# A change to a kernel

A Trainium2 kernel in Tile for eight cores. Each change is traced through the code before it is run; then its result is given, and at the end why.

## The inputs

From the reference program:

~~~python
D_MODEL = 2048
BATCH = 1
SEQ = 128
DEPTH = 1
DEC_BATCH = 1
DEC_SEQ = 512
PAST_LEN = 128
GRID_W = 64
N_HEADS = 8
QK_NOPE_DIM = 128
ROPE_DIM = 64
V_DIM = 128
KV_RANK = 256
ATTN_W = N_HEADS * V_DIM
CONV_W = D_MODEL - ATTN_W
CONV_K = 3
Q_COLS = N_HEADS * (QK_NOPE_DIM + ROPE_DIM)
IN_COLS = Q_COLS + KV_RANK + ROPE_DIM + 3 * CONV_W
D_FF = -(-8 * D_MODEL // (3 * 256)) * 256
Q_BLOCK = 128
ROPE_THETA = 10000.0
EPS = 1e-6
kernel_name = "hybrid_mla_shortconv_diffusion_step"
_drawn_inputs = setup_float32
def setup_float32(seed: int = 0) -> dict:
    key = jax.random.key(0)
    ks = jax.random.split(key, 24)
    f32 = jnp.float32
    def nrm(k, shape, s=1.0):
        return jax.random.normal(k, shape, f32) * s
    def gain(k, shape):
        return 1.0 + 0.05 * jax.random.normal(k, shape, f32)
    return {
        'x_prompt': nrm(ks[0], (BATCH, SEQ, D_MODEL)),
        'x_sample': nrm(ks[1], (DEC_BATCH, DEC_SEQ, D_MODEL)),
        'cache_ckv': nrm(ks[2], (DEC_BATCH, DEPTH, PAST_LEN, KV_RANK)),
        'cache_krope': nrm(ks[3], (DEC_BATCH, DEPTH, PAST_LEN, ROPE_DIM)),
        'c': nrm(ks[4], (DEC_BATCH, D_MODEL)),
        'c_ctx': nrm(ks[5], (D_MODEL,)),
        'w_ada': nrm(ks[6], (DEPTH, D_MODEL, 6 * D_MODEL), 0.5 * D_MODEL ** -0.5),
        'b_ada': nrm(ks[7], (DEPTH, 6 * D_MODEL), 0.02),
        'g_norm1': gain(ks[8], (DEPTH, D_MODEL)),
        'w_in': nrm(ks[9], (DEPTH, D_MODEL, IN_COLS), D_MODEL ** -0.5),
        'g_kv': gain(ks[10], (DEPTH, KV_RANK)),
        'w_uk': nrm(ks[11], (DEPTH, KV_RANK, N_HEADS, QK_NOPE_DIM), KV_RANK ** -0.5),
        'w_uv': nrm(ks[12], (DEPTH, KV_RANK, N_HEADS, V_DIM), KV_RANK ** -0.5),
        'w_conv': nrm(ks[13], (DEPTH, CONV_K, CONV_W), CONV_K ** -0.5),
        'g_attn_out': gain(ks[14], (DEPTH, ATTN_W)),
        'g_conv_out': gain(ks[15], (DEPTH, CONV_W)),
        'w_out': nrm(ks[16], (DEPTH, D_MODEL, D_MODEL), D_MODEL ** -0.5),
        'g_norm2': gain(ks[17], (DEPTH, D_MODEL)),
        'w_gate_up': nrm(ks[18], (DEPTH, D_MODEL, 2 * D_FF), D_MODEL ** -0.5),
        'w_down': nrm(ks[19], (DEPTH, D_FF, D_MODEL), D_FF ** -0.5),
        'g_final': gain(ks[20], (D_MODEL,)),
    }
def setup_float32(seed=0):
    import zlib
    import numpy as np
    out = dict(_drawn_inputs(seed))
    spreads = {}
    factors = {'cache_krope': 3.351, 'g_attn_out': 5.654, 'g_conv_out': 5.62, 'g_norm2': 4.099}
    for name, (base, spread) in spreads.items():
        noise = np.random.default_rng([zlib.crc32(name.encode()), seed]).standard_normal(out[name].shape)
        drawn = base * np.exp(spread * noise) if base else spread * noise
        out[name] = __import__('jax').numpy.asarray(drawn.astype(out[name].dtype))
    for name, factor in factors.items():
        out[name] = (out[name] * factor).astype(out[name].dtype)
    return out
def setup_inputs():
    return {k: jnp.asarray(v).astype(jnp.bfloat16) for k, v in setup_float32(0).items()}
~~~

## The kernel

This version passes the check below. Parts that the changes do not touch are left out, as marked.

~~~python
import numpy as np
import ml_dtypes
from concourse import mybir
import concourse.bass as bass
BF = mybir.dt.bfloat16
F32 = mybir.dt.float32
AF = mybir.ActivationFunctionType
ALU = mybir.AluOpType
AX = mybir.AxisListType
EPS = 1e-6
ALL8 = ("core_a", "core_b", "hbm")
GROUPS = [list(range(8))]
SCALE = float((128 + 64) ** -0.5)
def input_shard_spec():
    return {
        "x_sample": (None, ALL8, None),
        "x_prompt": (None, ALL8, None),
        "g_norm1": (None, ALL8),
        "g_norm2": (None, ALL8),
        "g_attn_out": (None, ALL8),
        "g_conv_out": (None, ALL8),
        "w_conv": (None, None, ALL8),
# ... lines 23 to 27 left out
def _constants():
    bf = ml_dtypes.bfloat16
    ident = np.eye(128, dtype=np.float32)
# ... lines 31 to 47 left out
    cols = np.tile(np.arange(64, dtype=np.float32), 8)
# ... lines 49 to 57 left out
def kernel(tc, ins, outs):
    nc = tc.nc
    PE, ACT, DVE, PL, SP = nc.tensor, nc.scalar, nc.vector, nc.gpsimd, nc.sync
# ... lines 61 to 63 left out
    def dep(inst, after):
        tc.add_manual_dep(inst.ins, after.ins.name,
                          mybir.DependencyInfo(mybir.DependencyClass.Sync, mybir.DependencyReason.DATA),
                          reason="pace")
    with tc.sbuf_pool(name="sb", bufs=1) as pool, \
# ... lines 69 to 71 left out
        def at(name, shape, dt, off):
            return pool.tile(shape, dt, name=name, offset=off)
        def nbytes(shape, dt):
            n = 1
            for s in shape[1:]:
                n *= s
            n *= 4 if dt == F32 else 2
            return (n + 63) // 64 * 64
        class Region:
            def __init__(self, size):
                self.base = top[0]
                self.size = size
                top[0] += size
                self.cur = 0
            def reset(self):
                self.cur = 0
            def __call__(self, name, shape, dt):
                t = at(name, shape, dt, self.base + self.cur)
                self.cur += nbytes(shape, dt)
                assert self.cur <= self.size, (name, self.cur, self.size)
                return t
        def big():
            return psb.tile([128, 1024], F32, name="big")
        def small(shape, dt):
            return pss.tile(shape, dt, name="small")
        R1 = Region(47104)
        R1b = Region(32768)
        R2 = Region(46 * 1024)
        RM = Region(20480)
        RY = Region(20608)
        RP = Region(212800 - top[0])
        cb = RP("cb", [128, 624], BF)
        ident = cb[:, 0:128]
# ... lines 105 to 112 left out
        vecT = RP("vecT", [128, 21], F32)
# ... lines 114 to 118 left out
        modT = RP("modT", [128, 3, 2, 2], F32)
# ... lines 120 to 128 left out
        X2o = RP("X2o", [128, 5, 256], BF)
        Rn = RP("Rn", [128, 640], F32)
        rowc = RP("rowc", [1, 640], BF)
        rowa = RP("rowa", [1, 640], BF)
        rowy = RP("rowy", [1, 640], BF)
        rg_c = RP("rg_c", [8, 640], BF)
        rg_a = RP("rg_a", [8, 640], BF)
        rg_y = RP("rg_y", [8, 640], BF)
        crow = RP("crow", [32, 128], BF)
        cg = RP("cg", [128, 8, 2, 80], BF)
        yl = [RP(f"yl{m}", [128, 642], BF) for m in range(2)]
        sqt = RP("sqt", [128, 640], BF)
# ... lines 141 to 148 left out
        wq = R1("wq", [128, 16, 256], BF)
        adaX = [ada1[0], ada1[1], at("ada_2", [128, 16, 256], BF, R1.base + 24576), at("ada_5", [128, 16, 256], BF, R1.base + 24576 + 10240)]
        ckT = at("ckT", [128, 2, 640], BF, R1.base + 16384 + 4096)
        hown = R1("hown", [128, 16, 80], BF)
        wcv = [R1b(f"wcv{i}", [128, 16, 128], BF) for i in range(3)]
        hg = [R1b(f"hg{i}", [128, 8, 4, 80], BF) for i in range(4)]
        mc = RM("mc", [128, 8, 640], BF)
        ma = RM("ma", [128, 8, 640], BF)
# ... lines 157 to 171 left out
        V = R2("V", [128, 6, 128], BF)
# ... lines 173 to 175 left out
        P = [R2(f"P{i}", [128, 640], BF) for i in range(5)]
        PT = R2("PT", [128, 5, 512], BF)
        PTp = R2("PTp", [128, 128], BF)
        xTo = R2("xTo", [128, 16, 80], BF)
        oa = R2("oa", [128, 640], BF)
        cvr = R2("cvr", [128, 640], BF)
        cvs = R2("cvs", [128, 640], BF)
# ... lines 183 to 201 left out
        PL.memset(zp[:, 642:643], 0.0)
        def ada_src(a, k0, k1):
            return ins["w_ada"][0, k0 * 128:k1 * 128, bass.ds(pid * 256 + a * 2048, 256)].rearrange("(k p) n -> p k n", p=128)
        GN1, BAD, GN2, GAT, GCV, WCV = 0, 2, 14, 16, 17, 18
        for a in (1, 0):
            for h in range(2):
                SP.dma_start(out=ada1[a][:, 8 * h:8 * h + 8, :], in_=ada_src(a, 8 * h, 8 * h + 8))
            if a == 1:
                SP.dma_start(out=rowsA[0:2, :], in_=ins["g_norm1"][0].rearrange("(m p) -> m p", p=128))
                b6 = ins["b_ada"][0].rearrange("(a q) -> a q", a=6)
                for m in range(2):
                    SP.dma_start(out=rowsA[2 + 6 * m:8 + 6 * m, :], in_=b6[:, bass.ds(pid * 256 + m * 128, 128)])
        def w_in_src(c0, n, dyn, k0=0, k1=16):
            c = bass.ds(pid * dyn + c0, n) if dyn else slice(c0, c0 + n)
            return ins["w_in"][0, k0 * 128:k1 * 128, c].rearrange("(k p) n -> p k n", p=128)
        def ld_wq(h):
            return SP.dma_start(out=wq[:, 8 * h:8 * h + 8, :], in_=w_in_src(0, 256, 192, 8 * h, 8 * h + 8))
        ld_wq(0)
        def rsq(dst, src, tmp):
            n = src.shape[0]
            ACT.activation(tmp, src, AF.Ln, bias=eps_t[0:n, :])
            ACT.activation(dst, tmp, AF.Exp, scale=-0.5)
        def warm(n, cols=512):
            pw = small([128, 512], F32)
            for _ in range(n):
                PE.matmul(pw[:, 0:cols], lhsT=ident, rhs=cb[:, 0:cols], start=True, stop=True)
        ACT.activation(xhat[:], x_own[:], AF.Square, scale=float(2048 ** -0.5), accum_out=st[0:80, 0:1])
        rsq(st[0:80, 1:2], st[0:80, 0:1], st[0:80, 1:2])
        for h in range(2):
            px = small([128, 8, 80], BF)
            for k in range(8):
                PE.transpose(px[:, k, :], x_own[:, (8 * h + k) * 128:(8 * h + k + 1) * 128], ident[0:80, 0:80])
            DVE.tensor_copy(xTo[:, 8 * h:8 * h + 8, :], px[:])
        pt = small([128, 32], BF)
        PE.transpose(pt[:], crow[:], ident[0:32, 0:32])
        ACT.activation(sgc[:], pt[:], AF.Exp, scale=-1.0)
        DVE.tensor_scalar(xhat[:], x_own[:], st[0:80, 1:2], None, ALU.mult)
        DVE.tensor_scalar(sgc[:], sgc[:], 1.0, None, ALU.add)
        DVE.reciprocal(sgc[:], sgc[:])
        DVE.tensor_tensor(cT[:].rearrange("p g k -> p (g k)"), pt[:], sgc[:], ALU.mult)
        ACT.dma_start(out=rowsB[0:2, :], in_=ins["g_norm2"][0].rearrange("(m p) -> m p", p=128))
        ACT.dma_start(out=rowsB[2:3, :], in_=ins["g_attn_out"][:, :])
        ACT.dma_start(out=rowsB[3:4, :], in_=ins["g_conv_out"][:, :])
        ACT.dma_start(out=rowsB[4:7, :], in_=ins["w_conv"][0])
        warm(5)
        pm = big()
        pmv = pm[:].rearrange("p (m x) -> p m x", m=2)
        def ada_mm(a, h):
            for m in range(2):
                for k in range(8 * h, 8 * h + 8):
                    PE.matmul(pmv[:, m, 2 * a:2 * a + 2], lhsT=ada1[a][:, k, m * 128:(m + 1) * 128], rhs=cT[:, :, k],
                              start=(k == 0), stop=(k == 15))
        for h in range(2):
            px = small([128, 8, 80], BF)
            for k in range(8):
                PE.transpose(px[:, k, :], xhat[:, (8 * h + k) * 128:(8 * h + k + 1) * 128], ident[0:80, 0:80])
            DVE.tensor_copy(hown[:, 8 * h:8 * h + 8, :], px[:])
        ada_mm(1, 0)
        warm(1)
        ada_mm(1, 1)
        pt = small([128, 14], BF)
        PE.transpose(pt[:], rowsA[:], ident[0:14, 0:14])
        DVE.tensor_copy(vecT[:, 0:14], pt[:])
        warm(2)
        ada_mm(0, 0)
        warm(2)
        ada_mm(0, 1)
        def bcol(a):
            return vecT[:, BAD:BAD + 12].rearrange("p (m a) -> p m a", m=2)[:, :, a].unsqueeze(2).broadcast_to([128, 2, 2])
        DVE.tensor_tensor(blk[:, :, 0, :], pmv[:, :, 2:4], bcol(1), ALU.add)
        DVE.scalar_tensor_tensor(blk[:, :, 0, :], blk[:, :, 0, :], 1.0,
                                 vecT[:, GN1:GN1 + 2].unsqueeze(2).broadcast_to([128, 2, 2]), ALU.add, ALU.mult)
        blk_done = DVE.tensor_tensor(blk[:, :, 1, :], pmv[:, :, 0:2], bcol(0), ALU.add)
        cc_cm = tc.collective(
            replica_groups=GROUPS, sems=16,
            shared_outs=[modg[:]] + [t[:] for t in hg] + [xr[:], cg[:], mc[:], ma[:], rg_c[:], rg_a[:], rg_y[:], g2all[:], X2o[:]]
            + [t[:] for t in yg])
        cc = cc_cm.__enter__()
        sem = iter(cc.sems)
        def send(out, in_, **kw):
            s = next(sem)
            n = cc.remote_dma_broadcast_einops(out, in_, remote_sem=s, **kw)
            cc.wait_inc(s, n, acquire=[out])
        send(modg[:], blk[:].rearrange("p m a g -> p (m a g)"), repeat="R p x -> S p R x")
        mv = modg[:].rearrange("p r (m a g) -> p (r m) a g", m=2, a=2)
        mods = []
        for c in range(4):
            for g, lo, hi in ((1, 0, 64), (0, 64, 80)):
                k = 4 * c
                hv = hown[:, k:k + 2, lo:hi]
                DVE.tensor_tensor(hv, hv, mv[:, k:k + 2, 0, g].unsqueeze(2).broadcast_to([128, 2, hi - lo]), ALU.mult)
                last = DVE.tensor_tensor(hv, hv, mv[:, k:k + 2, 1, g].unsqueeze(2).broadcast_to([128, 2, hi - lo]), ALU.add)
                for k in range(4 * c + 2, 4 * c + 4):
                    ACT.activation(hown[:, k, lo:hi], hown[:, k, lo:hi], AF.Identity, bias=mv[:, k, 1, g:g + 1], scale=mv[:, k, 0, g:g + 1])
            mods.append(last)
            send(hg[c][:], hown[:, 4 * c:4 * c + 4, :], repeat="R p k t -> S p R k t")
        dep(ld_wq(1), mods[0])
        for h in range(2):
            dep(SP.dma_start(out=wckv[:, 8 * h:8 * h + 8, :], in_=w_in_src(1536, 320, 0, 8 * h, 8 * h + 8)), mods[3])
        for h in range(2):
            PL.tensor_copy(wq[:, 8 * h:8 * h + 8, 192:256], wckv[:, 8 * h:8 * h + 8, 256:320])
        def ld_conv(i, after=None):
            for h in range(2):
                d = SP.dma_start(out=wcv[i][:, 8 * h:8 * h + 8, :], in_=w_in_src(1856 + 1024 * i, 128, 128, 8 * h, 8 * h + 8))
                if after is not None:
                    dep(d, after)
        ld_conv(2)
        SP.dma_start(out=gkv[:], in_=ins["g_kv"][0:1, :].broadcast_to([80, 256]))
        SP.dma_start(out=cos_f[:], in_=cf_d[0:64, 0:1024])
        pt = small([128, 7], BF)
        PE.transpose(pt[:], rowsB[:], ident[0:7, 0:7])
        DVE.tensor_copy(vecT[:, 14:21], pt[:])
        def hs(k, prompt):
            t = hg[k // 4]
            return t[:, :, k % 4, 64:80] if prompt else t[:, :, k % 4, 0:64]
        def step(ps, w, c0, k):
            PE.matmul(ps[:, 0:512], lhsT=w[:, k, c0:c0 + 128], rhs=hs(k, 0), start=(k == 0), stop=(k == 15))
            return PE.matmul(ps[:, 512:640], lhsT=w[:, k, c0:c0 + 128], rhs=hs(k, 1), start=(k == 0), stop=(k == 15))
        def part(ps, w, k0, k1, c0=0):
            for k in range(k0, k1):
                last = step(ps, w, c0, k)
            return last
# ... lines 324 to 340 left out
        SP.dma_start(out=ckc[:], in_=ins["cache_ckv"][0, 0])
        SP.dma_start(out=krc[:], in_=ins["cache_krope"][0, 0])
        SP.dma_start(out=wuk[:], in_=ins["w_uk"][0, :, 0, :].rearrange("(k p) n -> p k n", p=128))
        SP.dma_start(out=wuv[:], in_=ins["w_uv"][0, :, 0, :].rearrange("(k p) n -> p k n", p=128))
# ... lines 345 to 375 left out
        def ld_ada(a, buf, after):
            for h in range(2):
                dep(SP.dma_start(out=adaX[buf][:, 8 * h:8 * h + 8, :], in_=ada_src(a, 8 * h, 8 * h + 8)), after)
        ld_ada(2, 0, u_end)
        ld_ada(4, 1, u_end)
        def scores(i):
            s = big()
            if i < 4:
                q0, segs = i * 128, ((0, 512), (512, 640))
            else:
                q0, segs = 512, ((640, 768),)
            o = segs[0][0]
            for a, b in segs:
                PE.matmul(s[:, a - o:b - o], lhsT=qn[:, q0:q0 + 128], rhs=kT[:, a:b], start=True, stop=False)
                PE.matmul(s[:, a - o:b - o], lhsT=qr[:, q0:q0 + 128], rhs=krT[:, a:b], start=False, stop=True)
            n = segs[-1][1] - o
            c = 8 + 4 * i
            DVE.reduce_max(st[:, c:c + 1], s[:, 0:n], axis=AX.X)
            DVE.tensor_scalar(st[:, c + 1:c + 2], st[:, c:c + 1], -SCALE, None, ALU.mult)
            ACT.activation(P[i][:, 0:n], s[:, 0:n], AF.Exp, bias=st[:, c + 1:c + 2], scale=SCALE, accum_out=st[:, c + 2:c + 3])
            DVE.reciprocal(st[:, c + 3:c + 4], st[:, c + 2:c + 3])
            DVE.tensor_scalar(P[i][:, 0:n], P[i][:, 0:n], st[:, c + 3:c + 4], None, ALU.mult)
        def transp(i):
            if i < 4:
                pp = small([128, 5, 128], BF)
                for t in range(5):
                    PE.transpose(pp[:, t, :], P[i][:, t * 128:(t + 1) * 128], ident)
                ACT.copy(PT[:, :, i * 128:(i + 1) * 128], pp[:])
            else:
                pp = small([128, 128], BF)
                PE.transpose(pp[:], P[4][:, 0:128], ident)
                ACT.copy(PTp[:], pp[:])
        pcg = big()
        g_mid = part(pcg, wcv[1], 0, 4)
        pc = small([128, 3, 128], BF)
        for r in range(2):
            PE.transpose(pc[:, r, :], ckc[:, r * 128:(r + 1) * 128], ident)
        PE.transpose(pc[0:64, 2, :], krc[:], ident)
        DVE.tensor_copy(ckcT[:], pc[:, 0:2, :])
        DVE.tensor_copy(krT[:, 512:640], pc[0:64, 2, :])
        pk = big()
        for r in range(2):
            PE.matmul(pk[:, 0:512], lhsT=wuk[:, r, :], rhs=ckT[:, r, 0:512], start=(r == 0), stop=(r == 1))
        for r in range(2):
            PE.matmul(pk[:, 512:640], lhsT=wuk[:, r, :], rhs=ckcT[:, r, :], start=(r == 0), stop=(r == 1))
        for r in range(2):
            PE.matmul(pk[:, 640:768], lhsT=wuk[:, r, :], rhs=ckT[:, r, 512:640], start=(r == 0), stop=(r == 1))
        ACT.copy(kT[:], pk[:, 0:768])
        part(pcg, wcv[1], 4, 10)
        pv = big()
        for i in range(6):
            for r in range(2):
                l = ckcT[:, r, :] if i == 4 else ckT[:, r, (0 if i < 4 else 512) + (i % 5) * 128:(0 if i < 4 else 512) + (i % 5) * 128 + 128]
                PE.matmul(pv[:, i * 128:(i + 1) * 128], lhsT=l, rhs=wuv[:, r, :], start=(r == 0), stop=(r == 1))
        ACT.copy(V[:].rearrange("p i d -> p (i d)"), pv[:, 0:768])
        scores(0)
        g_end = part(pcg, wcv[1], 10, 16)
        ld_ada(3, 2, g_mid)
        for h in range(2):
            dep(SP.dma_start(out=wo[:, 8 * h:8 * h + 8, :], in_=ins["w_out"][0, 1024 * h:1024 * h + 1024, :].rearrange("(k p) n -> p k n", p=128)), g_end)
        DVE.tensor_tensor(zp[:, 1:513], pcg[:, 0:512], us[:, 0:512], ALU.mult)
        DVE.tensor_tensor(zp[:, 514:642], pcg[:, 512:640], us[:, 512:640], ALU.mult)
        ACT.activation(yc[:], zp[:, 0:641], AF.Copy, scale=vecT[:, WCV:WCV + 1])
        DVE.scalar_tensor_tensor(yc[:], zp[:, 1:642], vecT[:, WCV + 1:WCV + 2], yc[:], ALU.mult, ALU.add)
        DVE.scalar_tensor_tensor(yc[:], zp[:, 2:643], vecT[:, WCV + 2:WCV + 3], yc[:], ALU.mult, ALU.add)
        def rowsum(row, sqs):
            pw = small([1, 512], F32)
            pw2 = small([1, 128], F32)
            for i, q in enumerate(sqs):
                PE.matmul(pw[:], lhsT=ones_c[:], rhs=q[:, 0:512], start=(i == 0), stop=(i == len(sqs) - 1))
                PE.matmul(pw2[:], lhsT=ones_c[:], rhs=q[:, 512:640], start=(i == 0), stop=(i == len(sqs) - 1))
            ACT.copy(row[:, 0:512], pw[:])
            return ACT.copy(row[:, 512:640], pw2[:])
        def ada_step(pm, n, k):
            for m in range(2):
                PE.matmul(pm[:, 512 * m:512 * m + 2], lhsT=adaX[n][:, k, m * 128:(m + 1) * 128], rhs=cT[:, :, k],
                          start=(k == 0), stop=(k == 15))
        def ada_fin(pm, n, a):
            return DVE.tensor_tensor(modT[:, n, :, :], pm[:].rearrange("p (m x) -> p m x", m=2)[:, :, 0:2], bcol(a), ALU.add)
        pbg = big()
        part(pbg, wcv[0], 0, 4)
        transp(0)
        scores(1)
        part(pbg, wcv[0], 4, 10)
        transp(1)
        scores(2)
        b_end = part(pbg, wcv[0], 10, 16)
        DVE.tensor_tensor(cvr[:, 0:512], pbg[:, 0:512], yc[:, 0:512], ALU.mult)
        DVE.tensor_tensor(cvr[:, 512:640], pbg[:, 512:640], yc[:, 513:641], ALU.mult)
        DVE.tensor_scalar(cvs[:], cvr[:], vecT[:, GCV:GCV + 1], None, ALU.mult)
        send(mc[:], cvs[:], repeat="R p t -> S p R t")
        scores(3)
        transp(2)
        scores(4)
        ACT.activation(sqt[:], cvr[:], AF.Square)
        pm = big()
        for k in range(16):
            ada_step(pm, 0, k)
            if k % 4 == 3:
                warm(1)
        ada_fin(pm, 0, 2)
        rowsum(rowc, [sqt])
        send(rg_c[:], rowc[:], repeat="R p t -> S (R p) t")
        transp(3)
        transp(4)
        pc = small([128, 2, 128], BF)
        for r in range(2):
            PE.transpose(pc[:, r, :], ckT[:, r, 512:640], ident)
        DVE.tensor_copy(cn_out[:], pc[:].rearrange("p r n -> p (r n)"))
        pc = small([128, 64], BF)
        PE.transpose(pc[:], krT[:, 640:768], ident[0:64, 0:64])
        DVE.tensor_copy(kn_out[:], pc[:])
        po = big()
        for t in range(5):
            PE.matmul(po[:, 0:512], lhsT=V[:, t, :], rhs=PT[:, t, :], start=(t == 0), stop=(t == 4))
        PE.matmul(po[:, 512:640], lhsT=V[:, 5, :], rhs=PTp[:], start=True, stop=True)
        oa_ev = DVE.tensor_scalar(oa[:], po[:, 0:640], vecT[:, GAT:GAT + 1], None, ALU.mult)
        send(ma[:], oa[:], repeat="R p t -> S p R t")
        ACT.activation(cvr[:], po[:, 0:640], AF.Square)
        R2.reset()
        Rb = R2("Rb", [128, 2, 640], F32)
        Tc = R2("Tc", [128, 2, 640], F32)
        Ty = R2("Ty", [128, 2, 640], F32)
        vv = R2("vv", [128, 640], F32)
        x2b = R2("x2b", [128, 2, 640], BF)
        X2t = R2("X2t", [128, 5, 256], BF)
        sqy = [R2(f"sqy{m}", [128, 640], BF) for m in range(2)]
        r2_ffn = R2.cur
        def rstd(dst, rg, ones):
            pb = big()
            PE.matmul(pb[:, 0:512], lhsT=ones[:], rhs=rg[:, 0:512], start=True, stop=True)
            PE.matmul(pb[:, 512:640], lhsT=ones[:], rhs=rg[:, 512:640], start=True, stop=True)
            rsq(dst, pb[:, 0:640], dst)
        def wout(ps, m, src, base, r0=0, r1=8):
            for r in range(r0, r1):
                w = wo[:, base + r, m * 128:(m + 1) * 128]
                PE.matmul(ps[:, 0:512], lhsT=w, rhs=src[:, r, 0:512], start=(r == 0), stop=(r == 7))
                PE.matmul(ps[:, 512:640], lhsT=w, rhs=src[:, r, 512:640], start=(r == 0), stop=(r == 7))
        groups = ((1, 0, 512), (0, 512, 640))
        def seg(ap, g):
            return ap.rearrange("p (r t) -> p r t", r=8)
        GR = [R2(f"GR{i}", [128, 640], F32) for i in range(2)]
        def conv_fin(m, pa):
            DVE.tensor_tensor(vv[:], pa[:, 0:640], Rb[:, 1, :], ALU.mult)
            for g, lo, hi in groups:
                xv = xr[:, m, :, 0:64] if g else xr[:, m, :, 64:80]
                DVE.scalar_tensor_tensor(seg(Tc[:, m, lo:hi], g), seg(vv[:, lo:hi], g), modT[:, 0, m, g:g + 1], xv, ALU.mult, ALU.add)
            for g, lo, hi in groups:
                DVE.tensor_scalar(Ty[:, m, lo:hi], Tc[:, m, lo:hi], modT[:, 1, m, g:g + 1], None, ALU.mult)
        def attn_fin(m, pa):
            DVE.tensor_tensor(vv[:], pa[:, 0:640], GR[1][:], ALU.mult)
            last = DVE.tensor_tensor(yl[m][:, 0:640], vv[:], Ty[:, m, :], ALU.add)
            send(yg[m][:], yl[m][:], repeat="R p t -> S p R t")
            DVE.tensor_tensor(vv[:], pa[:, 0:640], GR[0][:], ALU.mult)
            DVE.tensor_tensor(x2[:, m, :], vv[:], Tc[:, m, :], ALU.add)
            ACT.activation(sqy[m][:], x2[:, m, :], AF.Square)
            ACT.copy(x2b[:, m, :], x2[:, m, :])
            return last
        def gr_mk(m):
            for g, lo, hi in groups:
                ACT.activation(GR[0][:, lo:hi], Rb[:, 0, lo:hi], AF.Copy, scale=modT[:, 0, m, g:g + 1])
            for g, lo, hi in groups:
                ACT.activation(GR[1][:, lo:hi], GR[0][:, lo:hi], AF.Copy, scale=modT[:, 1, m, g:g + 1])
        pms = [psb.tile([128, 1024], F32, name="big") for _ in range(1)]
        pa = big()
        wout(pa, 0, mc, 8, 0, 3)
        rowsum(rowa, [cvr])
        send(rg_a[:], rowa[:], repeat="R p t -> S (R p) t")
        for r in range(3, 8):
            wout(pa, 0, mc, 8, r, r + 1)
            for k in range(4 * (r - 3), min(16, 4 * (r - 3) + 4)):
                ada_step(pms[0], 1, k)
        ada_fin(pms[0], 1, 4)
        DVE.scalar_tensor_tensor(modT[:, 1, :, :], modT[:, 1, :, :], 1.0,
                                 vecT[:, GN2:GN2 + 2].unsqueeze(2).broadcast_to([128, 2, 2]), ALU.add, ALU.mult)
        rstd(Rb[:, 1, :], rg_c, ones_h)
        pm = big()
        for k in range(16):
            ada_step(pm, 2, k)
            if k % 4 == 3:
                warm(1)
        ada3_done = ada_fin(pm, 2, 3)
        for m in range(2):
            DVE.tensor_copy(yl[m][:, 640:642], modT[:, 2, m, :])
        conv_fin(0, pa)
        pa = big()
        wout(pa, 0, ma, 0, 0, 2)
        rstd(Rb[:, 0, :], rg_a, ones_h)
        gr_mk(0)
        wout(pa, 0, ma, 0, 2, 8)
        attn_fin(0, pa)
        gr_mk(1)
        pa = big()
        wout(pa, 1, mc, 8)
        conv_fin(1, pa)
        pa = big()
        wout(pa, 1, ma, 0)
        y_last = attn_fin(1, pa)
        R1.reset()
        R1b.reset()
        ada5 = at("ada5", [128, 16, 256], BF, R1b.base + 24576)
        guA = R1("guA", [128, 16, 2, 256], BF)
        guB = R1("guB", [128, 16, 960], BF)
        wd = R1b("wd", [128, 5, 2048], BF)
        wd5 = R1b("wd5", [64, 2048], BF)
        def gu_src(i, c0, n, k0, k1):
            return ins["w_gate_up"][0, k0 * 128:k1 * 128, bass.ds(pid * 704 + i * 5632 + c0, n)].rearrange("(k p) n -> p k n", p=128)
        for i in range(2):
            for h in range(2):
                dep(SP.dma_start(out=guA[:, 8 * h:8 * h + 8, i, :], in_=gu_src(i, 0, 256, 8 * h, 8 * h + 8)), ada3_done)
        SP.dma_start(out=bsel[:], in_=cf_d[:, 1024:1152])
        SP.dma_start(out=gF[:], in_=bass.AP(tensor=ins["g_final"], offset=0, ap=[[256, 8], [0, 16], [1, 256]]))
        SP.dma_start(out=b2row[:], in_=ins["b_ada"][0:1, bass.ds(pid * 256 + 5 * 2048, 256)].broadcast_to([2, 256]))
        SP.dma_start(out=outs[2][0, 0], in_=cn_out[:])
        SP.dma_start(out=outs[3][0, 0], in_=kn_out[:])
        def ld_guB(h, after):
            for i in range(2):
                dep(SP.dma_start(out=guB[:, 4 * h:4 * h + 4, 512 * i:512 * i + 448], in_=gu_src(i, 256, 448, 4 * h, 4 * h + 4)), after)
        ld_guB(0, y_last)
        RM.reset()
        act = RM("act", [128, 6, 640], BF)
        Sj = [RM(f"Sj{i}", [128, 2048], BF) for i in range(2)]
        tg = [R2(f"tg{i}", [128, 640], F32) for i in range(2)]
        tu = [R2(f"tu{i}", [128, 640], F32) for i in range(2)]
        sg = [R2(f"sg{i}", [128, 640], BF) for i in range(2)]
        def gu_w(kind, k, i):
            if kind == 2:
                return guB[:, k, 384:512]
            if i < 2:
                return guA[:, k, kind, i * 128:(i + 1) * 128]
            return guB[:, k, 512 * kind + (i - 2) * 128:512 * kind + (i - 1) * 128]
        def ffn_mm(ps, kind, i, m):
            for r in range(8):
                k = 2 * r + m
                w = gu_w(kind, k, i)
                s, e = (m == 0 and r == 0), (m == 1 and r == 7)
                PE.matmul(ps[:, 0:512], lhsT=w, rhs=yg[m][:, r, 0:512], start=s, stop=e)
                last = PE.matmul(ps[:, 512:642], lhsT=w, rhs=yg[m][:, r, 512:642], start=s, stop=e)
            return last
        def ffn_out(i, pg, pu, n):
            b = i % 2
            u0 = 128 - n
            DVE.tensor_tensor(tg[b][0:n, :], pg[0:n, 0:640], Rn[0:n, :], ALU.mult)
            DVE.tensor_copy(bias[0:n, 4 * b:4 * b + 2], pg[0:n, 640:642])
            DVE.tensor_copy(bias[0:n, 4 * b + 2:4 * b + 4], pu[u0:128, 640:642])
            for g, lo, hi in groups:
                ACT.activation(sg[b][0:n, lo:hi], tg[b][0:n, lo:hi], AF.Silu, bias=bias[0:n, 4 * b + g:4 * b + g + 1])
            DVE.tensor_tensor(tu[b][0:n, :], pu[u0:128, 0:640], Rn[u0:128, :], ALU.mult)
            for g, lo, hi in groups:
                DVE.scalar_tensor_tensor(act[0:n, i, lo:hi], tu[b][0:n, lo:hi], bias[0:n, 4 * b + 2 + g:4 * b + 3 + g],
                                         sg[b][0:n, lo:hi], ALU.add, ALU.mult)
        rowy_ev = rowsum(rowy, sqy)
        send(rg_y[:], rowy[:], repeat="R p t -> S (R p) t")
        for h in range(1, 4):
            ld_guB(h, rowy_ev)
        PL.tensor_copy(guB[:, :, 448:512], guB[:, :, 896:960])
        for h in range(2):
            SP.dma_start(out=ada5[:, 8 * h:8 * h + 8, :], in_=ada_src(5, 8 * h, 8 * h + 8))
        for j in range(5):
            px = small([128, 2, 128], BF)
            for m in range(2):
                PE.transpose(px[:, m, :], x2b[:, m, j * 128:(j + 1) * 128], ident)
            DVE.tensor_copy(X2t[:, j, :], px[:].rearrange("p m n -> p (m n)"))
        send(X2o[:], X2t[:], rearrange="R (S t) j n -> S (R t) j n")
        def rstd_y():
            for lo, hi in ((0, 512), (512, 640)):
                pb = small([128, hi - lo], F32)
                PE.matmul(pb[:], lhsT=ones_d[:], rhs=rg_y[:, lo:hi], start=True, stop=True)
                ACT.activation(Rn[:, lo:hi], pb[:], AF.Ln, bias=eps_t[:])
            ACT.activation(Rn[:], Rn[:], AF.Exp, scale=-0.5)
            ACT.preload_act_table_set("silu_and_others")
        pre = [big(), big(), big()]
        ffn_mm(pre[0], 0, 0, 0)
        ffn_mm(pre[1], 1, 0, 0)
        ffn_mm(pre[2], 0, 1, 0)
        rstd_y()
        ffn_mm(pre[0], 0, 0, 1)
        ffn_mm(pre[1], 1, 0, 1)
        ffn_out(0, pre[0], pre[1], 128)
        for i in range(1, 5):
            if i == 1:
                pgs = [pre[2], big()]
                ffn_mm(pgs[0], 0, 1, 1)
            else:
                pgs = [big(), big()]
                for m in range(2):
                    ffn_mm(pgs[0], 0, i, m)
            for m in range(2):
                f_last = ffn_mm(pgs[1], 1, i, m)
            ffn_out(i, pgs[0], pgs[1], 128)
            if i == 1:
                for t in range(5):
                    dep(SP.dma_start(out=wd[:, t, :], in_=ins["w_down"][0, t * 128:(t + 1) * 128, :]), f_last)
                SP.dma_start(out=wd5[:], in_=ins["w_down"][0, 640:704, :])
            if i == 2:
                pg = small([2, 256], F32)
                for k in range(16):
                    PE.matmul(pg[:], lhsT=cT[:, :, k], rhs=ada5[:, k, :], start=(k == 0), stop=(k == 15))
                DVE.tensor_tensor(g2row[:], pg[:], b2row[:], ALU.add)
                send(g2all[:], g2row[:], repeat="R p n -> S (R p) n")
            if i == 3:
                for g in range(2):
                    pg = small([128, 256], F32)
                    PE.matmul(pg[:], lhsT=selg[0:16, g, :], rhs=g2all[:], start=True, stop=True)
                    ACT.copy(G2[:, g, :], pg[:])
        p5 = big()
        for m in range(2):
            ffn_mm(p5, 2, 5, m)
        ffn_out(5, p5, p5, 64)
        cc_cm.__exit__(None, None, None)
        R1.reset()
        Gj = [R1(f"Gj{j}", [128, 2048], BF) for j in range(5)]
        Yj = [R1(f"Yj{j}", [128, 8, 256], BF) for j in range(5)]
        zt = [at(f"zt{i}", [128, 256], F32, R2.base + i * 1024) for i in range(2)]
        zs = [at(f"zs{i}", [128, 256], F32, R2.base + 2048 + i * 1024) for i in range(2)]
        yo = [at(f"yo{i}", [128, 256], BF, R2.base + 4096 + i * 512) for i in range(2)]
        cc_cm = tc.collective(replica_groups=GROUPS, sems=15, shared_outs=[t[:] for t in Gj] + [t[:] for t in Yj])
        cc = cc_cm.__enter__()
        sem = iter(cc.sems)
        def down(j, h):
            pd = big()
            for t in range(6):
                l = act[:, t, j * 128:(j + 1) * 128] if t < 5 else act[0:64, 5, j * 128:(j + 1) * 128]
                for n in range(2):
                    c0 = h * 1024 + n * 512
                    w = wd[:, t, c0:c0 + 512] if t < 5 else wd5[:, c0:c0 + 512]
                    PE.matmul(pd[:, n * 512:(n + 1) * 512], lhsT=l, rhs=w, start=(t == 0), stop=(t == 5))
            c0 = h * 1024
            ACT.copy(Sj[j % 2][:, c0:c0 + 512], pd[:, 0:512])
            DVE.tensor_copy(Sj[j % 2][:, c0 + 512:c0 + 1024], pd[:, 512:1024])
            send(Gj[j][:, c0:c0 + 1024], Sj[j % 2][:, c0:c0 + 1024], rearrange="R (S t) n -> S (R t) n")
        def fin_a(j):
            b = j % 2
            pz = small([128, 256], F32)
            for b in range(2):
                for q in range(4):
                    c = 2 * q + b
                    PE.matmul(pz[32 * q:32 * q + 32, :], lhsT=wide[:, 16 * (1 - b):16 * (1 - b) + 32], rhs=Gj[j][:, c * 256:(c + 1) * 256],
                              start=(b == 0), stop=(b == 1), tile_position=(0, 32 * q))
            b = j % 2
# ... lines 716 to 719 left out
        def fin_b(j):
            b = j % 2
            pq = small([128, 1], F32)
            PE.matmul(pq[:], lhsT=bsel[:], rhs=st[:, 32 + j:33 + j], start=True, stop=True)
            DVE.tensor_scalar(st[:, 40 + j:41 + j], pq[:], EPS, None, ALU.add)
            PL.tensor_tensor(st[:, 48 + j:49 + j], st[:, 40 + j:41 + j], mhalf[:], ALU.pow)
            DVE.scalar_tensor_tensor(yo[b][:], zt[b][:], st[:, 48 + j:49 + j], gF[:], ALU.mult, ALU.mult)
            send(Yj[j][:], yo[b][:], repeat="R (c t) n -> S (R t) c n", sizes={"c": 8})
            dst = outs[1][0, j * 128:(j + 1) * 128, :] if j < 4 else outs[0][0]
            SP.dma_start(out=dst, in_=Yj[j][:].rearrange("p c n -> p (c n)"))
# ... lines 730 to 740 left out
~~~

## The check

Each version is built for the chip and then run in the instruction-level simulator with its race detector on. The run must end, and the outputs must be finite and agree with the reference within bounds. A version can fail by a data race, a semaphore race, a deadlock, NaN or inf, wrong values, a read of memory that it has not written, or a refusal by the build. The simulator fills memory that was never written with NaN and refuses most reads of bytes that still belong to an earlier tile. Tile gives a tile its slot at its first write; tiles of one tag take their slots in the order in which the code first writes them, while other ready work may be reordered; a deadlock over slots is found when the kernel is built. The race detector takes semaphore waits and drains, with what follows from them, as order. Queue order serves between TensorE's matmuls and transposes, except in the row-tile case below; on another engine it does not order a compute instruction's write after an earlier compute instruction's read, whatever the distance. It also counts as data races, when nothing orders them, two engines on one PSUM bank and 32-partition quadrant, reads included; two matmuls from different row tiles of one tiling mode into one bank and quadrant; and two Pool instructions in which different Q7 cores both read or both write the same 16 partitions, the cores being counted from each operand's start partition. A wait on an engine's compute instruction covers its earlier compute instructions. Most reads of SBUF or PSUM bytes last written under another tensor's name are refused, padding included.

## Change 1, to the kernel above

~~~diff
--- before.py
+++ after.py
@@ -214,9 +214,10 @@
         def w_in_src(c0, n, dyn, k0=0, k1=16):
             c = bass.ds(pid * dyn + c0, n) if dyn else slice(c0, c0 + n)
             return ins["w_in"][0, k0 * 128:k1 * 128, c].rearrange("(k p) n -> p k n", p=128)
-        def ld_wq(h):
-            return SP.dma_start(out=wq[:, 8 * h:8 * h + 8, :], in_=w_in_src(0, 256, 192, 8 * h, 8 * h + 8))
-        ld_wq(0)
+        def ld_wq(k0, k1):
+            return SP.dma_start(out=wq[:, k0:k1, :], in_=w_in_src(0, 256, 192, k0, k1))
+        ld_wq(0, 8)
+        ld_wq(8, 12)
         def rsq(dst, src, tmp):
             n = src.shape[0]
             ACT.activation(tmp, src, AF.Ln, bias=eps_t[0:n, :])
@@ -243,7 +244,6 @@
         ACT.dma_start(out=rowsB[2:3, :], in_=ins["g_attn_out"][:, :])
         ACT.dma_start(out=rowsB[3:4, :], in_=ins["g_conv_out"][:, :])
         ACT.dma_start(out=rowsB[4:7, :], in_=ins["w_conv"][0])
-        warm(5)
         pm = big()
         pmv = pm[:].rearrange("p (m x) -> p m x", m=2)
         def ada_mm(a, h):
@@ -257,14 +257,11 @@
                 PE.transpose(px[:, k, :], xhat[:, (8 * h + k) * 128:(8 * h + k + 1) * 128], ident[0:80, 0:80])
             DVE.tensor_copy(hown[:, 8 * h:8 * h + 8, :], px[:])
         ada_mm(1, 0)
-        warm(1)
         ada_mm(1, 1)
         pt = small([128, 14], BF)
         PE.transpose(pt[:], rowsA[:], ident[0:14, 0:14])
         DVE.tensor_copy(vecT[:, 0:14], pt[:])
-        warm(2)
         ada_mm(0, 0)
-        warm(2)
         ada_mm(0, 1)
         def bcol(a):
             return vecT[:, BAD:BAD + 12].rearrange("p (m a) -> p m a", m=2)[:, :, a].unsqueeze(2).broadcast_to([128, 2, 2])
@@ -286,16 +283,17 @@
         mv = modg[:].rearrange("p r (m a g) -> p (r m) a g", m=2, a=2)
         mods = []
         for c in range(4):
+            n = 2 if c == 0 else 4
             for g, lo, hi in ((1, 0, 64), (0, 64, 80)):
                 k = 4 * c
-                hv = hown[:, k:k + 2, lo:hi]
-                DVE.tensor_tensor(hv, hv, mv[:, k:k + 2, 0, g].unsqueeze(2).broadcast_to([128, 2, hi - lo]), ALU.mult)
-                last = DVE.tensor_tensor(hv, hv, mv[:, k:k + 2, 1, g].unsqueeze(2).broadcast_to([128, 2, hi - lo]), ALU.add)
-                for k in range(4 * c + 2, 4 * c + 4):
+                hv = hown[:, k:k + n, lo:hi]
+                DVE.tensor_tensor(hv, hv, mv[:, k:k + n, 0, g].unsqueeze(2).broadcast_to([128, n, hi - lo]), ALU.mult)
+                last = DVE.tensor_tensor(hv, hv, mv[:, k:k + n, 1, g].unsqueeze(2).broadcast_to([128, n, hi - lo]), ALU.add)
+                for k in range(4 * c + n, 4 * c + 4):
                     ACT.activation(hown[:, k, lo:hi], hown[:, k, lo:hi], AF.Identity, bias=mv[:, k, 1, g:g + 1], scale=mv[:, k, 0, g:g + 1])
             mods.append(last)
             send(hg[c][:], hown[:, 4 * c:4 * c + 4, :], repeat="R p k t -> S p R k t")
-        dep(ld_wq(1), mods[0])
+        dep(ld_wq(12, 16), mods[0])
         for h in range(2):
             dep(SP.dma_start(out=wckv[:, 8 * h:8 * h + 8, :], in_=w_in_src(1536, 320, 0, 8 * h, 8 * h + 8)), mods[3])
         for h in range(2):
@@ -405,8 +403,6 @@
                 pp = small([128, 128], BF)
                 PE.transpose(pp[:], P[4][:, 0:128], ident)
                 ACT.copy(PTp[:], pp[:])
-        pcg = big()
-        g_mid = part(pcg, wcv[1], 0, 4)
         pc = small([128, 3, 128], BF)
         for r in range(2):
             PE.transpose(pc[:, r, :], ckc[:, r * 128:(r + 1) * 128], ident)
@@ -421,7 +417,8 @@
         for r in range(2):
             PE.matmul(pk[:, 640:768], lhsT=wuk[:, r, :], rhs=ckT[:, r, 512:640], start=(r == 0), stop=(r == 1))
         ACT.copy(kT[:], pk[:, 0:768])
-        part(pcg, wcv[1], 4, 10)
+        pcg = big()
+        g_mid = part(pcg, wcv[1], 0, 4)
         pv = big()
         for i in range(6):
             for r in range(2):
@@ -429,7 +426,10 @@
                 PE.matmul(pv[:, i * 128:(i + 1) * 128], lhsT=l, rhs=wuv[:, r, :], start=(r == 0), stop=(r == 1))
         ACT.copy(V[:].rearrange("p i d -> p (i d)"), pv[:, 0:768])
         scores(0)
+        part(pcg, wcv[1], 4, 10)
+        scores(1)
         g_end = part(pcg, wcv[1], 10, 16)
+        transp(0)
         ld_ada(3, 2, g_mid)
         for h in range(2):
             dep(SP.dma_start(out=wo[:, 8 * h:8 * h + 8, :], in_=ins["w_out"][0, 1024 * h:1024 * h + 1024, :].rearrange("(k p) n -> p k n", p=128)), g_end)
@@ -452,32 +452,53 @@
                           start=(k == 0), stop=(k == 15))
         def ada_fin(pm, n, a):
             return DVE.tensor_tensor(modT[:, n, :, :], pm[:].rearrange("p (m x) -> p m x", m=2)[:, :, 0:2], bcol(a), ALU.add)
+        scores(2)
         pbg = big()
-        part(pbg, wcv[0], 0, 4)
-        transp(0)
-        scores(1)
-        part(pbg, wcv[0], 4, 10)
+        part(pbg, wcv[0], 0, 6)
         transp(1)
-        scores(2)
-        b_end = part(pbg, wcv[0], 10, 16)
+        scores(3)
+        part(pbg, wcv[0], 6, 12)
+        transp(2)
+        scores(4)
+        b_end = part(pbg, wcv[0], 12, 16)
         DVE.tensor_tensor(cvr[:, 0:512], pbg[:, 0:512], yc[:, 0:512], ALU.mult)
         DVE.tensor_tensor(cvr[:, 512:640], pbg[:, 512:640], yc[:, 513:641], ALU.mult)
-        DVE.tensor_scalar(cvs[:], cvr[:], vecT[:, GCV:GCV + 1], None, ALU.mult)
+        cvs_ev = DVE.tensor_scalar(cvs[:], cvr[:], vecT[:, GCV:GCV + 1], None, ALU.mult)
         send(mc[:], cvs[:], repeat="R p t -> S p R t")
-        scores(3)
-        transp(2)
-        scores(4)
-        ACT.activation(sqt[:], cvr[:], AF.Square)
+        transp(3)
+        transp(4)
         pm = big()
         for k in range(16):
             ada_step(pm, 0, k)
+        ada_fin(pm, 0, 2)
+        ACT.activation(sqt[:], cvr[:], AF.Square)
+        po = big()
+        for t in range(5):
+            PE.matmul(po[:, 0:512], lhsT=V[:, t, :], rhs=PT[:, t, :], start=(t == 0), stop=(t == 4))
+        PE.matmul(po[:, 512:640], lhsT=V[:, 5, :], rhs=PTp[:], start=True, stop=True)
+        oa_ev = DVE.tensor_scalar(oa[:], po[:, 0:640], vecT[:, GAT:GAT + 1], None, ALU.mult)
+        send(ma[:], oa[:], repeat="R p t -> S p R t")
+        ACT.activation(cvr[:], po[:, 0:640], AF.Square)
+        pm = big()
+        for k in range(16):
+            ada_step(pm, 1, k)
             if k % 4 == 3:
                 warm(1)
-        ada_fin(pm, 0, 2)
+        ada_fin(pm, 1, 4)
+        DVE.scalar_tensor_tensor(modT[:, 1, :, :], modT[:, 1, :, :], 1.0,
+                                 vecT[:, GN2:GN2 + 2].unsqueeze(2).broadcast_to([128, 2, 2]), ALU.add, ALU.mult)
         rowsum(rowc, [sqt])
         send(rg_c[:], rowc[:], repeat="R p t -> S (R p) t")
-        transp(3)
-        transp(4)
+        rowsum(rowa, [cvr])
+        send(rg_a[:], rowa[:], repeat="R p t -> S (R p) t")
+        pm = big()
+        for k in range(16):
+            ada_step(pm, 2, k)
+            if k % 4 == 3:
+                warm(1)
+        ada3_done = ada_fin(pm, 2, 3)
+        for m in range(2):
+            DVE.tensor_copy(yl[m][:, 640:642], modT[:, 2, m, :])
         pc = small([128, 2, 128], BF)
         for r in range(2):
             PE.transpose(pc[:, r, :], ckT[:, r, 512:640], ident)
@@ -485,13 +506,6 @@
         pc = small([128, 64], BF)
         PE.transpose(pc[:], krT[:, 640:768], ident[0:64, 0:64])
         DVE.tensor_copy(kn_out[:], pc[:])
-        po = big()
-        for t in range(5):
-            PE.matmul(po[:, 0:512], lhsT=V[:, t, :], rhs=PT[:, t, :], start=(t == 0), stop=(t == 4))
-        PE.matmul(po[:, 512:640], lhsT=V[:, 5, :], rhs=PTp[:], start=True, stop=True)
-        oa_ev = DVE.tensor_scalar(oa[:], po[:, 0:640], vecT[:, GAT:GAT + 1], None, ALU.mult)
-        send(ma[:], oa[:], repeat="R p t -> S p R t")
-        ACT.activation(cvr[:], po[:, 0:640], AF.Square)
         R2.reset()
         Rb = R2("Rb", [128, 2, 640], F32)
         Tc = R2("Tc", [128, 2, 640], F32)
@@ -536,34 +550,17 @@
                 ACT.activation(GR[0][:, lo:hi], Rb[:, 0, lo:hi], AF.Copy, scale=modT[:, 0, m, g:g + 1])
             for g, lo, hi in groups:
                 ACT.activation(GR[1][:, lo:hi], GR[0][:, lo:hi], AF.Copy, scale=modT[:, 1, m, g:g + 1])
-        pms = [psb.tile([128, 1024], F32, name="big") for _ in range(1)]
         pa = big()
-        wout(pa, 0, mc, 8, 0, 3)
-        rowsum(rowa, [cvr])
-        send(rg_a[:], rowa[:], repeat="R p t -> S (R p) t")
-        for r in range(3, 8):
-            wout(pa, 0, mc, 8, r, r + 1)
-            for k in range(4 * (r - 3), min(16, 4 * (r - 3) + 4)):
-                ada_step(pms[0], 1, k)
-        ada_fin(pms[0], 1, 4)
-        DVE.scalar_tensor_tensor(modT[:, 1, :, :], modT[:, 1, :, :], 1.0,
-                                 vecT[:, GN2:GN2 + 2].unsqueeze(2).broadcast_to([128, 2, 2]), ALU.add, ALU.mult)
+        wout(pa, 0, mc, 8)
         rstd(Rb[:, 1, :], rg_c, ones_h)
-        pm = big()
-        for k in range(16):
-            ada_step(pm, 2, k)
-            if k % 4 == 3:
-                warm(1)
-        ada3_done = ada_fin(pm, 2, 3)
-        for m in range(2):
-            DVE.tensor_copy(yl[m][:, 640:642], modT[:, 2, m, :])
         conv_fin(0, pa)
+        warm(4)
         pa = big()
         wout(pa, 0, ma, 0, 0, 2)
         rstd(Rb[:, 0, :], rg_a, ones_h)
         gr_mk(0)
         wout(pa, 0, ma, 0, 2, 8)
-        attn_fin(0, pa)
+        y_first = attn_fin(0, pa)
         gr_mk(1)
         pa = big()
         wout(pa, 1, mc, 8)
@@ -571,18 +568,21 @@
         pa = big()
         wout(pa, 1, ma, 0)
         y_last = attn_fin(1, pa)
+        warm(4)
         R1.reset()
         R1b.reset()
-        ada5 = at("ada5", [128, 16, 256], BF, R1b.base + 24576)
-        guA = R1("guA", [128, 16, 2, 256], BF)
+        guA = R1b("guA", [128, 16, 2, 256], BF)
+        ada5 = R1b("ada5", [128, 16, 256], BF)
+        wd4 = R1b("wd4", [128, 2048], BF)
+        wd5 = R1b("wd5", [64, 2048], BF)
+        wd03 = R1("wd03", [128, 4, 2048], BF)
         guB = R1("guB", [128, 16, 960], BF)
-        wd = R1b("wd", [128, 5, 2048], BF)
-        wd5 = R1b("wd5", [64, 2048], BF)
+        wd = [wd03[:, t, :] for t in range(4)] + [wd4[:], wd5[:]]
         def gu_src(i, c0, n, k0, k1):
             return ins["w_gate_up"][0, k0 * 128:k1 * 128, bass.ds(pid * 704 + i * 5632 + c0, n)].rearrange("(k p) n -> p k n", p=128)
         for i in range(2):
             for h in range(2):
-                dep(SP.dma_start(out=guA[:, 8 * h:8 * h + 8, i, :], in_=gu_src(i, 0, 256, 8 * h, 8 * h + 8)), ada3_done)
+                dep(SP.dma_start(out=guA[:, 8 * h:8 * h + 8, i, :], in_=gu_src(i, 0, 256, 8 * h, 8 * h + 8)), y_first if i else oa_ev)
         SP.dma_start(out=bsel[:], in_=cf_d[:, 1024:1152])
         SP.dma_start(out=gF[:], in_=bass.AP(tensor=ins["g_final"], offset=0, ap=[[256, 8], [0, 16], [1, 256]]))
         SP.dma_start(out=b2row[:], in_=ins["b_ada"][0:1, bass.ds(pid * 256 + 5 * 2048, 256)].broadcast_to([2, 256]))
@@ -591,7 +591,6 @@
         def ld_guB(h, after):
             for i in range(2):
                 dep(SP.dma_start(out=guB[:, 4 * h:4 * h + 4, 512 * i:512 * i + 448], in_=gu_src(i, 256, 448, 4 * h, 4 * h + 4)), after)
-        ld_guB(0, y_last)
         RM.reset()
         act = RM("act", [128, 6, 640], BF)
         Sj = [RM(f"Sj{i}", [128, 2048], BF) for i in range(2)]
@@ -624,19 +623,6 @@
             for g, lo, hi in groups:
                 DVE.scalar_tensor_tensor(act[0:n, i, lo:hi], tu[b][0:n, lo:hi], bias[0:n, 4 * b + 2 + g:4 * b + 3 + g],
                                          sg[b][0:n, lo:hi], ALU.add, ALU.mult)
-        rowy_ev = rowsum(rowy, sqy)
-        send(rg_y[:], rowy[:], repeat="R p t -> S (R p) t")
-        for h in range(1, 4):
-            ld_guB(h, rowy_ev)
-        PL.tensor_copy(guB[:, :, 448:512], guB[:, :, 896:960])
-        for h in range(2):
-            SP.dma_start(out=ada5[:, 8 * h:8 * h + 8, :], in_=ada_src(5, 8 * h, 8 * h + 8))
-        for j in range(5):
-            px = small([128, 2, 128], BF)
-            for m in range(2):
-                PE.transpose(px[:, m, :], x2b[:, m, j * 128:(j + 1) * 128], ident)
-            DVE.tensor_copy(X2t[:, j, :], px[:].rearrange("p m n -> p (m n)"))
-        send(X2o[:], X2t[:], rearrange="R (S t) j n -> S (R t) j n")
         def rstd_y():
             for lo, hi in ((0, 512), (512, 640)):
                 pb = small([128, hi - lo], F32)
@@ -646,12 +632,25 @@
             ACT.preload_act_table_set("silu_and_others")
         pre = [big(), big(), big()]
         ffn_mm(pre[0], 0, 0, 0)
+        ffn_mm(pre[2], 0, 1, 0)
+        rowy_ev = rowsum(rowy, sqy)
+        send(rg_y[:], rowy[:], repeat="R p t -> S (R p) t")
+        for h in range(4):
+            ld_guB(h, rowy_ev)
+        PL.tensor_copy(guB[:, :, 448:512], guB[:, :, 896:960])
+        for h in range(2):
+            SP.dma_start(out=ada5[:, 8 * h:8 * h + 8, :], in_=ada_src(5, 8 * h, 8 * h + 8))
         ffn_mm(pre[1], 1, 0, 0)
-        ffn_mm(pre[2], 0, 1, 0)
+        ffn_mm(pre[0], 0, 0, 1)
         rstd_y()
-        ffn_mm(pre[0], 0, 0, 1)
         ffn_mm(pre[1], 1, 0, 1)
         ffn_out(0, pre[0], pre[1], 128)
+        for j in range(5):
+            px = small([128, 2, 128], BF)
+            for m in range(2):
+                PE.transpose(px[:, m, :], x2b[:, m, j * 128:(j + 1) * 128], ident)
+            DVE.tensor_copy(X2t[:, j, :], px[:].rearrange("p m n -> p (m n)"))
+        send(X2o[:], X2t[:], rearrange="R (S t) j n -> S (R t) j n")
         for i in range(1, 5):
             if i == 1:
                 pgs = [pre[2], big()]
@@ -664,9 +663,8 @@
                 f_last = ffn_mm(pgs[1], 1, i, m)
             ffn_out(i, pgs[0], pgs[1], 128)
             if i == 1:
-                for t in range(5):
-                    dep(SP.dma_start(out=wd[:, t, :], in_=ins["w_down"][0, t * 128:(t + 1) * 128, :]), f_last)
-                SP.dma_start(out=wd5[:], in_=ins["w_down"][0, 640:704, :])
+                for t in range(6):
+                    dep(SP.dma_start(out=wd[t], in_=ins["w_down"][0, t * 128:min(704, (t + 1) * 128), :]), f_last)
             if i == 2:
                 pg = small([2, 256], F32)
                 for k in range(16):
@@ -683,9 +681,8 @@
             ffn_mm(p5, 2, 5, m)
         ffn_out(5, p5, p5, 64)
         cc_cm.__exit__(None, None, None)
-        R1.reset()
-        Gj = [R1(f"Gj{j}", [128, 2048], BF) for j in range(5)]
-        Yj = [R1(f"Yj{j}", [128, 8, 256], BF) for j in range(5)]
+        Gj = [at(f"Gj{j}", [128, 2048], BF, R1b.base + 4096 * j) for j in range(5)]
+        Yj = [at(f"Yj{j}", [128, 8, 256], BF, R1.base + 16384 + 4096 * j) for j in range(5)]
         zt = [at(f"zt{i}", [128, 256], F32, R2.base + i * 1024) for i in range(2)]
         zs = [at(f"zs{i}", [128, 256], F32, R2.base + 2048 + i * 1024) for i in range(2)]
         yo = [at(f"yo{i}", [128, 256], BF, R2.base + 4096 + i * 512) for i in range(2)]
@@ -698,7 +695,7 @@
                 l = act[:, t, j * 128:(j + 1) * 128] if t < 5 else act[0:64, 5, j * 128:(j + 1) * 128]
                 for n in range(2):
                     c0 = h * 1024 + n * 512
-                    w = wd[:, t, c0:c0 + 512] if t < 5 else wd5[:, c0:c0 + 512]
+                    w = wd[t][:, c0:c0 + 512]
                     PE.matmul(pd[:, n * 512:(n + 1) * 512], lhsT=l, rhs=w, start=(t == 0), stop=(t == 5))
             c0 = h * 1024
             ACT.copy(Sj[j % 2][:, c0:c0 + 512], pd[:, 0:512])
~~~

### Trace

1. The hunks in order.
 - `ld_wq(k0, k1)` loads k 0-8 and 8-12 early and 12-16 after `mods[0]`.
 - Several `warm` calls go (tag small).
 - The modulation of `hown` uses n = 2 for c = 0 and n = 4 otherwise.
 - `pcg` is allocated after `pk`; `scores`, `transp`, `part` and the ada steps are reordered (tags big and small).
 - `po` moves up, and `rowa`, ada 1 and ada 2 move before `R2.reset()`.
 - `pms` goes, and `wout` on mc runs whole.
 - R1 and R1b are laid out anew: guA, ada5, wd4, wd5 in R1b; wd03, guB in R1. The guA waits change.
 - The rowy sum, guB loads and X2t transposes move into the FFN start.
 - `wd` becomes a list; Gj and Yj get explicit offsets.

2. Is wq fully loaded? The three calls cover 0-8, 8-12 and 12-16. `PL.tensor_copy(wq[:, 8*h:8*h+8, 192:256], ...)` overwrites columns 192:256 after both parts, by the tile dependency. The early load of k 8-12 lands at 8·512 to 12·512 = 4096 to 6144 of wq. The old late load may have been late because another tile lies there; `adaX[2]` sits at R1.base + 24576 and ada1 is allocated in omitted lines. wq is allocated by `R1("wq")`; ckT is at base + 20480 = 16384 + 4096. Its companions are in omitted lines, so this cannot be settled further; the write goes under the same name as the first half.

3. Modulation with n = 4 at c = 1: `hown[:, 4:8, lo:hi]` against `mv[:, 4:8, 0, g]` broadcast to [128, 4, 64]. mv has 16 entries (r m). `range(4*c+4, 4*c+4)` is empty, so ACT does nothing. At c = 0, k = 0:2 on DVE and 2, 3 on ACT. Inside the g loop `k` is reset to 4c. All 16 k are modulated once; shapes agree.

4. Big slots. A tile of [128, 1024] F32 takes two banks. The pool sizes are omitted; `pre = [big(), big(), big()]` with `pgs` needing `big()` beside `pre[2]` shows three live at least. With small taking at least two banks (rowsum holds pw and pw2), three big slots fill six of eight banks. The order after the change: pk, pcg, pv, s0, s1, s2, pbg, s3, s4, pm, po, pm, pm, then pa.
 - pcg (second) lives until zp is computed. pv takes slot 3; s0 takes pk's slot after `kT`; s1 takes pv's after V; s2 takes a slot after s0's exp; pcg ends at `us` multiplication, which is written before `pbg`.
 - pbg, s3, s4, with s1 and s2 released by ACT and DVE only. None waits for a later write in the code: pbg's readers follow b_end, and s3 and s4 need two other slots, freed by s1 and s2.
 - Nothing cycles.

5. Small slots. `rowsum(rowc)` needs pw and pw2 together, then `rowsum(rowa)` again; each pair is read by ACT. `transp` uses one. `warm(1)` inside the ada loop uses one and is free of readers. With two slots, no tile is held across a wait for a third.

6. Scores and transp order. `transp(0)` follows scores(0), transp(1) follows scores(1), transp(2) and scores(4) follow scores(2), and transp(3), transp(4) follow scores(3) and scores(4). po reads PT[:, t, 0:512] after transp(0..3) and PTp after transp(4). All writes precede the reads.

7. cvr is reused. `ACT.activation(sqt, cvr, Square)` is written before `ACT.activation(cvr, po, Square)`, so the order is sqt's read, then the overwrite, tracked by tile. `rowsum(rowa, [cvr])` reads cvr as BF after. modT[:, 1] is written by `ada_fin(pm, 1, 4)` and `+1`, GN2 from vecT columns 14:16, loaded earlier. modT[:, 2] feeds yl.

8. Are ada buffers in place? adaX[1] loaded by `ld_ada(4, 1, u_end)`, adaX[2] by `ld_ada(3, 2, g_mid)`. The latter overlays R1.base + 24576 to 32768. g_mid is now the end of `part(pcg, wcv[1], 0, 4)`, placed after pk. Nothing in that range is touched by the pcg move except what was dead already; hown at R1 may lie there, sent long before.

9. Send order. Originally mc, rg_c, ma, rg_a; now mc, ma, rg_c, rg_a. `next(sem)` draws one each: modg, 4 hg, xr (omitted), cg (omitted), mc, ma, rg_c, rg_a, yg0, yg1, rg_y, X2o, g2all = 16, as `sems=16`. The count is unchanged. X2o moves after rg_y, still one.

10. R2 reset and live tiles. ckT and cvs, oa, P, PT lie in R2 or R1. Tc, Rb and so on are written later by DVE and ACT. `cn_out` reads ckT at R1.base + 20480 to 23040 before guB writes it.

11. New layout in bytes. R1b: guA 16·2·256·2 = 16384; ada5 8192 (to 24576); wd4 4096 (to 28672); wd5 4096 (to 32768): equal to 32768, and the assert allows it. R1: wd03 16384, guB 16·960·2 = 30720, total 47104, equal. 

12. What did R1b hold? wcv 3·4096 = 12288, then hg 4·5120 = 20480, to 32768. guA at 0-16384 covers wcv[0..2] and hg[0] (12288-17408) in part. Its i = 0 DMA waits on `oa_ev`; the release of wcv and hg[0] depends on their last reads, `b_end`, by tile dependencies. oa_ev follows on PE in issue order, since po's matmuls come after pbg's and the Trainium skill states MATMULs complete in program order. ada5 at 16384-24576 covers hg[0..2]; wd4, wd5 hg[2..3]. hg is also a collective `shared_outs` tile, so peers write it; those writes arrive before `cc.wait_inc(..., acquire=[out])` and are all in by the time hg is read. Is a shared_out reusable before `__exit__`? The previous layout had wd in R1b 0-20480 and ada5 at 24576-32768, both over hg and written inside the same collective, so hg was already overlaid there.

13. Gj and Yj: Gj at R1b 0-20480 overlays guA (dead after i = 1) and ada5 (dead after i = 2) up to 20480. wd4 at 24576 and wd5 at 28672 stay clear of it. Yj at R1.base + 16384 to 36864 overlays guB 16384-47104; guB's last reader is `ffn_mm(p5, 2, 5, m)`. wd03 at 0-16384 stays clear. Gj receives remote writes: a peer may send only once both have entered the second collective; guA's local readers ended before p5. `shared_outs` of the second collective entry cover both sets, and its entry is the handshake.

14. wd operands: `wd[4] = wd4[:]`, `wd[5] = wd5[:]` with 64 rows; the DMA at t = 5 reads rows 640 to min(704, 768) = 704, 64 rows. `wd[t][:, c0:c0+512]` slices an AP; lhsT `act[0:64, 5]` has K = 64. wd03 overlays R1 0-16384 (ada1), dead.

15. FFN start. pre takes three big slots: pre[0] k-half m = 0, pre[2] next, then rowsum uses small. Is the first write order of tag big equal to allocation? pre[1] is allocated second but first written third. The slot comes at first write, so pre[0], pre[2], pre[1] occupy three slots.
 - Then `ffn_mm(pre[0], 0, 0, 1)`, rstd_y (small), `ffn_mm(pre[1], 1, 0, 1)`, `ffn_out(0)` frees pre[0] and pre[1]; pre[2] is completed at i = 1 with a new `big()`. No deadlock.
 - Accumulation: pre[0] starts at m = 0, r = 0 in its own banks, columns 0:512 in one bank and 512:642 in the next, so other groups do not clear its bits.

16. guB loads all wait on `rowy_ev`; `guB[:, :, 448:512]` is written by the Pool copy from 896:960, both after the loads: i = 0 writes 0:448, i = 1 512:960. gu_w for i = 2 reads 512·kind + 0:128. All written. guA alone serves i = 0 and 1. rowsum(rowy, sqy) needs both sqy, from `attn_fin`.

17. X2t's R2 place: r2_ffn tiles tg, tu, sg follow GR, separate from x2b and X2t. `ffn_out(0)` writes tg before X2t transposes without overlap. The last transposes read x2b while small is free.

18. Second collective's `X2o` is read in fin_a (partly omitted); its wait precedes `__exit__`. `warm(4)` after `y_last` reads `cb` and writes small only.

19. Weighing. Buffer totals fit exactly, send counts match, and slot chains close. The riskiest access is guA over hg[0] and wcv, waiting on oa_ev; it is closed by `b_end` ending hg's reads, with PE order. The remaining doubt is omitted R1 lines for the early wq load. The forecast is a pass.

Verdict before the run: it passes the check (chance of passing: 77 in 100).

### Result

The version passed the check.

## Why change 1 passed

A near version deadlocked:

~~~text
concourse.bass_interp.DeadlockException: Deadlock detected!
Tile Gj0_1574 (needed by I-1590, InstRemoteDMABroadcastHostgenTriggerAnt from kernel.py::691) is waiting for a slot of tag 'offset=0 bytes=4096 bufs=1 align_bytes=32' of pool 'sb' (bufs=1); live tiles on the bytes of that tag's free slots: wd03_1060.
Tile Gj1_1575 (needed by I-1590, InstRemoteDMABroadcastHostgenTriggerAnt from kernel.py::691) is waiting for a slot of tag 'offset=4096 bytes=4096 bufs=1 align_bytes=32' of pool 'sb' (bufs=1); live tiles on the bytes of that tag's free slots: wd03_1060.
[cut]
~~~

From that version to this one:

~~~diff
--- before.py
+++ after.py
@@ -682,7 +682,6 @@
         ffn_out(5, p5, p5, 64)
         cc_cm.__exit__(None, None, None)
-        R1.reset()
-        Gj = [R1(f"Gj{j}", [128, 2048], BF) for j in range(5)]
-        Yj = [R1(f"Yj{j}", [128, 8, 256], BF) for j in range(5)]
+        Gj = [at(f"Gj{j}", [128, 2048], BF, R1b.base + 4096 * j) for j in range(5)]
+        Yj = [at(f"Yj{j}", [128, 8, 256], BF, R1.base + 16384 + 4096 * j) for j in range(5)]
         zt = [at(f"zt{i}", [128, 256], F32, R2.base + i * 1024) for i in range(2)]
         zs = [at(f"zs{i}", [128, 256], F32, R2.base + 2048 + i * 1024) for i in range(2)]
~~~

The risky place is the second collective's buffers against `down`'s weights. `down` reads `wd03`, `wd4` and `wd5` for every j, and all its calls come after the entry of the second collective, which has `Gj` and `Yj` as `shared_outs`. Weights therefore are still live when that entry needs the Gj tiles.

`wd03` takes R1 bytes 0 to 16384. In the near version, `R1.reset()` and `R1(f"Gj{j}", ...)` put Gj at R1 bytes 0 to 20480. The message agrees: Gj0 at offset 0 and Gj1 at 4096 wait for slots on bytes of the live `wd03_1060`, for I-1590, a remote broadcast from line 691. By the line numbers of the diff, line 691 is `cc = cc_cm.__enter__()`, the collective's entry, not a send in `down`. The release of `wd03` needs every `down` read. The calls from j = 2 on refill `Sj`, which earlier sends read, and those sends write the Gj tiles that have no slot: a cycle that Tile finds at build.

The line that keeps this version right is `Gj = [at(..., R1b.base + 4096 * j) ...]`: R1b 0 to 20480, over `guA` and part of `ada5`. Their last reads are the i = 1 gate/up matmuls and the i = 2 `pg` matmuls. `wd4` starts at 24576. `Yj` at R1 16384 to 36864 overlays only `guB`, last read by `ffn_mm(p5, ...)`. The slot rule comes from the check's statement and the message, the lifetimes from the code.

Before change 1 the same `R1` lines were safe because `wd` and `wd5` lay in R1b.

On a chip. No chip run of this version is shown, and a pass in the simulator leaves that open.

The trace in hindsight. The forecast was right. Step 13 decided it: Gj is clear of `wd4` and `wd5`, Yj of `wd03`. It did not say that `down` still reads `wd03` after the second collective's entry has taken Gj, which is the near version's cycle, and step 19 ranked guA over hg[0] as riskiest instead.

False: step 12, "arrive before `cc.wait_inc(...)`", and step 18, "its wait precedes `__exit__`": that call only declares a count and executes nothing; later accesses of the acquired buffer wait. Step 9, "X2o moves after rg_y": it already followed rg_y; the 16 sends recount correctly if xr and cg, in left-out lines, are one each. Step 18, "Second collective's `X2o`": X2o is in the first collective's `shared_outs`. Step 12 names `b_end` as the last read of hg[0]: `b_end` covers k 12 to 15 and reads hg[3], while hg[0] is last read at k = 3 of `part(pbg, wcv[0], 0, 6)`, which is earlier, so the conclusion stands.

Steps 2, 8 and 14 lean on left-out R1 lines; the offsets 4096 to 6144 in step 2 are counted from an unprinted start of `wq`. The pass settles these doubts for the simulator.

To carry over. When weights move to another region, check every later tile placed there by offset against their last read. If a collective's entry or a send needs the new tile and that read cannot finish without it, Tile finds a slot deadlock at build.
